# A change to a kernel

A Trainium2 kernel in raw Bass for eight cores. Each change is traced through the code before it is run; then its result is given, and at the end why.

## The inputs

From the reference program:

~~~python
D_MODEL = 1024
BATCH = 16
SEQ = 2048
DEPTH = 1
RET_HEADS = 4
RET_DK = 128
RET_DV = 256
RET_CHUNK = 128
NSA_HEADS = 8
NSA_KV_GROUPS = 2
NSA_GROUP_HEADS = NSA_HEADS // NSA_KV_GROUPS
NSA_DK = 64
CMP_BLOCK = 32
CMP_STRIDE = 16
CMP_HIDDEN = 256
SEL_BLOCK = 64
SEL_TOPK = 8
WINDOW = 512
D_FF = 2816
CONV_W = 3
EPS = 1e-6
NEG = -1e30
FORCE = 1e9
IN_SIZES = (RET_HEADS * RET_DK, RET_HEADS * RET_DK, RET_HEADS * RET_DV, RET_HEADS * RET_DV,
            NSA_HEADS * NSA_DK,
            NSA_KV_GROUPS * NSA_DK, NSA_KV_GROUPS * NSA_DK, NSA_KV_GROUPS * NSA_DK,
            NSA_KV_GROUPS * NSA_DK, NSA_KV_GROUPS * NSA_DK, NSA_KV_GROUPS * NSA_DK,
            3 * NSA_HEADS, D_MODEL, D_MODEL)
N_IN = sum(IN_SIZES)
def setup_inputs(seed: int = 0) -> dict:
    key = jax.random.key(seed)
    ks = jax.random.split(key, 24)
    f32 = jnp.float32
    def nrm(k, shape, fan_in):
        return jax.random.normal(k, shape, f32) * (fan_in ** -0.5)
    def gain(k, shape):
        return 1.0 + 0.01 * jax.random.normal(k, shape, f32)
    L = DEPTH
    return {
        "x": jax.random.normal(ks[0], (BATCH, SEQ, D_MODEL), f32),
        "norm_mix": gain(ks[1], (L, D_MODEL)),
        "w_in": nrm(ks[2], (L, D_MODEL, N_IN), D_MODEL),
        "ret_gn_g": gain(ks[3], (L, RET_HEADS * RET_DV)),
        "cmp_pos_k": 0.02 * jax.random.normal(ks[4], (L, CMP_BLOCK, NSA_DK), f32),
        "cmp_w1_k": nrm(ks[5], (L, CMP_BLOCK * NSA_DK, CMP_HIDDEN), CMP_BLOCK * NSA_DK),
        "cmp_b1_k": 0.01 * jax.random.normal(ks[6], (L, CMP_HIDDEN), f32),
        "cmp_w2_k": nrm(ks[7], (L, CMP_HIDDEN, NSA_DK), CMP_HIDDEN),
        "cmp_pos_v": 0.02 * jax.random.normal(ks[8], (L, CMP_BLOCK, NSA_DK), f32),
        "cmp_w1_v": nrm(ks[9], (L, CMP_BLOCK * NSA_DK, CMP_HIDDEN), CMP_BLOCK * NSA_DK),
        "cmp_b1_v": 0.01 * jax.random.normal(ks[10], (L, CMP_HIDDEN), f32),
        "cmp_w2_v": nrm(ks[11], (L, CMP_HIDDEN, NSA_DK), CMP_HIDDEN),
        "w_ret_o": nrm(ks[12], (L, RET_HEADS * RET_DV, D_MODEL), RET_HEADS * RET_DV),
        "w_nsa_o": nrm(ks[13], (L, NSA_HEADS * NSA_DK, D_MODEL), NSA_HEADS * NSA_DK),
        "w_out": nrm(ks[14], (L, D_MODEL, D_MODEL), D_MODEL),
        "norm_ffn": gain(ks[15], (L, D_MODEL)),
        "w_up": nrm(ks[16], (L, D_MODEL, 2 * D_FF), D_MODEL),
        "conv_w": nrm(ks[17], (L, CONV_W, D_FF), CONV_W),
        "conv_b": 0.01 * jax.random.normal(ks[18], (L, D_FF), f32),
        "w_down": nrm(ks[19], (L, D_FF, D_MODEL), D_FF),
        "norm_final": gain(ks[20], (D_MODEL,)),
    }
~~~

## The kernel

This version passes the check below. Parts that the changes do not touch are left out, as marked.

~~~python
import contextlib
import numpy as np
import ml_dtypes
import concourse.bass as bass
import concourse.mybir as mybir
from concourse.bass_utils import run_bass_kernel_spmd
F32 = mybir.dt.float32
BF16 = mybir.dt.bfloat16
ALU = mybir.AluOpType
AF = mybir.ActivationFunctionType
AXX = mybir.AxisListType.X
S_LEN = 2048
D = 1024
DFF = 2816
NFC = DFF // 128
EPS = 1e-6
N_IN = 6424
O_RQ, O_RK, O_RV, O_RG, O_NQ, O_KCR, O_VCR, O_KS, O_VS, O_KW, O_VW, O_NG, O_GA, O_GB = (
    0, 512, 1024, 2048, 3072, 3584, 3712, 3840, 3968, 4096, 4224, 4352, 4376, 5400)
TT = 256
NSEQ = 2
NTOK = NSEQ * S_LEN
NTL = NTOK // TT
TPS = S_LEN // TT
class Lane:
    def __init__(self, eng, own=None):
        self.e = eng
        self.seen = {}
        self.own = own
        self.n = 0
    def wait_ge(self, sem, value):
        if value > self.seen.get(sem.name, 0):
            self.seen[sem.name] = value
            self.e.wait_ge(sem, value)
    def settle(self, ins):
        self.n += 1
        ins.then_inc(self.own, 1)
        self.e.wait_ge(self.own, self.n)
def ordinals(order, *kinds):
    out = {}
    for lab in order:
        if lab[0] in kinds:
            out[lab] = len(out) + 1
    return out
def running(order, kinds, of):
    out = [0]
    for lab in order:
        if lab[0] in kinds:
            out.append(out[-1] + of.get(lab[0], 0))
    return out
# ... lines 51 to 98 left out
class Prog:
    def __init__(self):
        self.nc = bass.Bass("TRN2", target_bir_lowering=False)
        self.in_names = []
        self.uid = 0
    def din(self, name, shape, dt=F32):
        self.in_names.append(name)
        return self.nc.dram_tensor(name, list(shape), dt, kind="ExternalInput").ap()
    def sb(self, name, shape, dt):
        self.uid += 1
        return self.st.enter_context(self.nc.sbuf_tensor(f"s{self.uid}_{name}", list(shape), dt))
    def sem(self, name):
        return self.sst.enter_context(self.nc.semaphore(name))
    def build(self):
# ... lines 113 to 131 left out
        self.cd = {}
# ... lines 133 to 135 left out
        self.out = nc.dram_tensor("out", [NTOK, D], F32, kind="ExternalOutput").ap()
        self.x1_scr = nc.dram_tensor("x1_scr", [NTOK, D], F32, kind="Internal").ap()
        self.ma_scr = nc.dram_tensor("ma_scr", [128, 8 * NTOK], BF16, kind="Internal").ap()
        self.mav = self.ma_scr.rearrange("p (c n) -> p c n", c=8)
        self.hT_scr = nc.dram_tensor("hT_scr", [128, 8, NTOK], BF16, kind="Internal").ap()
        self.wup_scr = nc.dram_tensor("wup_scr", [NFC, 128, 2048], BF16, kind="Internal").ap()
        self.wdn_scr = nc.dram_tensor("wdn_scr", [DFF, D], BF16, kind="Internal").ap()
        self.k_scr = nc.dram_tensor("k_scr", [128, 4, NTOK], BF16, kind="Internal").ap()
        self.w1_scr = nc.dram_tensor("w1_scr", [2, 128, 4096], BF16, kind="Internal").ap()
        self.wnq_scr = nc.dram_tensor("wnq_scr", [128, 4096], BF16, kind="Internal").ap()
        self.wno_scr = nc.dram_tensor("wno_scr", [128, 4096], BF16, kind="Internal").ap()
        self.wgb_scr = nc.dram_tensor("wgb_scr", [128, 8192], BF16, kind="Internal").ap()
        self.wout_scr = nc.dram_tensor("wout_scr", [128, 8192], BF16, kind="Internal").ap()
        self.vs_scr = nc.dram_tensor("vs_scr", [128, NTOK // 128, 130], BF16, kind="Internal").ap()
        self.vw_scr = nc.dram_tensor("vw_scr", [128, NTOK // 128, 130], BF16, kind="Internal").ap()
        with contextlib.ExitStack() as st, contextlib.ExitStack() as sst:
            self.st, self.sst = st, sst
            self.banks = [st.enter_context(nc.psum_tensor(f"psf{i}", [128, 512], F32)) for i in range(7)]
# ... lines 154 to 171 left out
            with contextlib.ExitStack() as st2, nc.psum_tensor("psbA", [128, 1024], BF16) as self.psb:
# ... lines 173 to 175 left out
            with contextlib.ExitStack() as outer:
# ... lines 177 to 181 left out
                with contextlib.ExitStack() as st2, nc.psum_tensor("bank7", [128, 512], F32) as self.bank7:
                    self.st = st2
                    self.pass_b()
                with contextlib.ExitStack() as st2, nc.psum_tensor("psbF", [128, 1024], BF16) as self.psb:
# ... lines 186 to 189 left out
    def alloc_x(self, n):
        self.junk = self.sb("junk", [128, D], BF16)
        self.xt = [self.sb(f"xt{i}", [128, D], F32) for i in range(4)]
        self.xn = [self.sb(f"xn{i}", [128, D], BF16) for i in range(n)]
    def load(self, lane, n, dst, src):
        lane.wait_ge(self.s_load[n % 8], 16 * (n // 8))
        lane.e.dma_start(out=dst, in_=src).then_inc(self.s_load[n % 8], 16)
    def landed(self, lane, upto):
        for j in range(8):
            lane.wait_ge(self.s_load[j], 16 * ((upto - j + 7) // 8))
    def load_cr(self, eng, s, k):
        for g in range(2):
            src = self.k_scr.rearrange("p k n -> k p n")[k, g * 64:(g + 1) * 64, :]
            src = src[:, s * S_LEN:(s + 1) * S_LEN]
            eng.dma_start(out=self.CR[k][0:64, g, :], in_=src).then_inc(self.s_cr[s][k], 16)
            eng.dma_start(out=self.CR[k][64:128, g, :].rearrange("p (t x) -> p t x", t=TPS)[:, :, 0:240],
                          in_=src.rearrange("p (t x) -> p t x", t=TPS)[:, :, 16:256]).then_inc(self.s_cr[s][k], 16)
    def hidden(self, eng, bank, k, nch, pairs):
        cr = self.CR[k].rearrange("p g (t q c) -> p g t q c", t=TPS, q=16)
        dst = bank[:, 0:256].rearrange("p (g t c) -> p g t c", g=2, t=TPS)
        for p in pairs:
            w = self.w1s[k][:, p, nch * 128:(nch + 1) * 128]
            q = 2 * (p % 8)
            if p < 8:
                ins = eng.matmul(dst, lhsT=w, rhs=cr[:, :, :, q, :], start=(p == 0), stop=False, skip_group_check=True)
            else:
                eng.matmul(dst[:, :, :, 0:15], lhsT=w, rhs=cr[:, :, :, q, 1:16], start=False, stop=(p == 15), skip_group_check=True)
                ins = eng.matmul(dst[:, :, 0:TPS - 1, 15], lhsT=w, rhs=cr[:, :, 1:TPS, q, 0], start=False, stop=(p == 15), skip_group_check=True)
        return ins
    def pass_a(self):
# ... lines 220 to 248 left out
        R = self.sb("R", [128, 4, 256], F32)
        Rb = self.sb("Rb", [128, 4, 256], BF16)
        inT = self.sb("inT4", [128, 512], BF16)
        on = self.sb("on4", [128, D], F32)
        stt = self.sb("stt", [128, 4, 6], F32)
        mv = self.sb("mv", [128, 4, 4], F32)
        SG = self.SG
# ... lines 256 to 259 left out
        hidT = [self.sb(f"hidT{k}", [128, 2, 2, 127], BF16) for k in range(2)]
        def project(t):
            out = [("tr", t, 0), ("tr", t, 1)]
            out += [("q", t, 0), ("k", t, 0), ("q", t, 1), ("k", t, 1)]
            out += [("v", t, 0, 0), ("v", t, 0, 1), ("zt", t, 0), ("g", t, 0, 0), ("g", t, 0, 1)]
            out += [("v", t, 1, 0), ("v", t, 1, 1), ("zt", t, 1), ("g", t, 1, 0), ("g", t, 1, 1)]
            return out
        order = [("sq", k // 2, k % 2) for k in range(4)]
        halves = [project(t) for t in range(2)]
        for t in range(2):
            order += [("xn", t, 0), ("xn", t, 1)] + halves[t][0:6]
        for half in halves:
            order += half[6:9] + half[11:14]
        for half in halves:
            order += half[9:11] + half[14:16]
        for t in range(NTL):
            fill = []
            if 1 <= t < NTL - 1:
                fill += [("sq", t + 1, 0), ("sq", t + 1, 1)]
            fill += [("key", t, 0), ("key", t, 1), ("val", t, 0)]
            if 1 <= t < NTL - 1:
                fill += [("xn", t + 1, 0), ("xn", t + 1, 1)]
            ya = [("ya", t - 1, cc) for cc in range(4)] if t >= 1 else []
            if t >= 1:
                fill += [("rot", t - 1, 1)]
            fill += [("val", t, 1)] + ya[0:1]
            new = project(t + 1) if 1 <= t < NTL - 1 else []
            fill += new[0:1] + ya[1:3] + new[1:2] + ya[3:4] + [("ga", t, 0)] + new[2:]
            fill += [("ga", t, 1), ("rot", t, 0), ("ga", t, 2), ("ga", t, 3)]
            core = []
            for c in range(2):
                core += [("inner", t, c), ("mix", t, c), ("kv", t, c, 0), ("kv", t, c, 1), ("norm", t, c)]
            n = 0
            for i, lab in enumerate(core):
                order.append(lab)
                upto = ((i + 1) * len(fill) + len(core) - 1) // len(core)
                order += fill[n:upto]
                n = max(n, upto)
        t = NTL - 1
        order += [("pos", t, k, nch) for k in range(2) for nch in range(2)]
        for s in range(NSEQ):
            order += [("hid", t, s, k, nch) for k in range(2) for nch in range(2)] + [("cmp", t, s, k) for k in range(2)]
            if s == 0:
                order += [("rot", t, 1)] + [("ya", t, cc) for cc in range(4)]
        GEN = ("q", "k", "v", "g", "ga", "key", "val", "ya", "pos", "hid", "cmp")
        gi = ordinals(order, *GEN)
        gen_act = running(order, GEN, {"q": 1, "k": 1, "v": 1, "g": 1, "ga": 1, "key": 1, "val": 1, "hid": 1, "cmp": 1})
        gen_dve = running(order, GEN, {"q": 1, "g": 1, "ya": 1, "pos": 1})
        ti = ordinals(order, "tr", "rot", "zt")
        tr_act = running(order, ("tr", "rot", "zt"), {"tr": 1})
        tr_dve = running(order, ("tr", "rot", "zt"), {"rot": 1, "zt": 1})
        ki = ordinals(order, "kv")
        s_act, s_dve, s_pool = self.sem("r_act"), self.sem("r_dve"), self.sem("r_pool")
# ... lines 313 to 324 left out
        def pe_body(eng):
            pe = Lane(eng)
            def gen_bank(lab):
                i = gi[lab]
                if i > 3:
                    pe.wait_ge(s_ga, gen_act[i - 3])
                    pe.wait_ge(s_gd, gen_dve[i - 3])
                return gen[(i - 1) % 3]
            def tr_bank(lab):
                pe.wait_ge(s_ta, tr_act[ti[lab] - 1])
                pe.wait_ge(s_td, tr_dve[ti[lab] - 1])
            def h_ready(t):
                pe.wait_ge(s_ta, tr_act[ti[("tr", t, 1)]])
            pe.wait_ge(s_const, 32)
            for lab in order:
# ... lines 340 to 376 left out
                elif kind in ("ga", "ya"):
# ... lines 378 to 382 left out
                    else:
                        self.landed(pe, 12)
                        pe.wait_ge(s_td, tr_dve[ti[("rot", t, 1)]])
                        w, rhs = wro, roT
                    for dc in range(2):
# ... lines 388 to 473 left out
        def act_body(eng):
            act = Lane(eng, s_act)
            for lab in order:
# ... lines 477 to 486 left out
                elif kind == "tr":
                    sub = lab[2]
                    act.wait_ge(s_tr, ti[lab])
                    if t >= 2:
                        act.wait_ge(s_gen, gi[("ga", t - 2, 3)])
                        act.wait_ge(s_h[b], 16 * (t // 2))
                    eng.copy(out=hTs[b][:, :, sub * 128:(sub + 1) * 128], in_=psb[:].rearrange("p (k j) -> p k j", k=8)).then_inc(s_ta, 1)
# ... lines 494 to 510 left out
                elif kind == "ga":
                    cc = lab[2]
                    if t >= 1:
                        act.wait_ge(s_gd, gen_dve[gi[("ya", t - 1, cc)]])
                    eng.activation(out=sga[:, 2 * cc:2 * cc + 2, :], in_=bank[:, :].rearrange("p (a n) -> p a n", a=2), func=AF.Sigmoid).then_inc(s_ga, 1)
                elif kind == "key":
# ... lines 517 to 556 left out
        def dve_body(eng):
# ... lines 558 to 565 left out
            for lab in order:
# ... lines 567 to 594 left out
                elif kind == "g":
# ... lines 596 to 598 left out
                    if t >= 2:
                        dve.wait_ge(s_tr, ti[("rot", t - 2, 1)])
                    eng.tensor_tensor(out=sgs[b][:, c, half * 512:(half + 1) * 512], in0=sig[m % 2][:], in1=bank[:, :], op=ALU.mult).then_inc(s_gd, 1)
                elif kind == "inner":
# ... lines 603 to 642 left out
                elif kind == "rot":
                    c = lab[2]
                    dve.wait_ge(s_tr, ti[lab])
                    if t >= 1:
                        dve.wait_ge(s_gen, gi[("ya", t - 1, 3)])
                    eng.tensor_tensor(out=roT[:, :, c * 128:(c + 1) * 128], in0=psb[:].rearrange("p (k j) -> p k j", k=8),
                                      in1=gng[:].unsqueeze(2).to_broadcast([128, 8, 128]), op=ALU.mult).then_inc(s_td, 1)
                elif kind == "ya":
                    cc = lab[2]
                    dve.wait_ge(s_gen, gi[lab])
                    dve.wait_ge(s_ga, gen_act[gi[("ga", t, cc)]])
                    dve.wait_ge(s_st, 16 * t)
                    eng.tensor_tensor(out=maT[:, 2 * cc:2 * cc + 2, :], in0=sga[:, 2 * cc:2 * cc + 2, :], in1=bank[:, :].rearrange("p (a n) -> p a n", a=2), op=ALU.mult).then_inc(s_gd, 1)
        def pool_body(eng):
            pool = Lane(eng, s_pool)
            pool.settle(eng.memset(mhalf[:], -0.5))
            wi = self.w_in.rearrange("(k p) n -> p k n", p=128)
            wo = self.w_ret_o.rearrange("(k p) n -> p k n", p=128)
            wu = self.w_up.rearrange("(k p) (h f c) -> k h p f c", p=128, h=2, c=128)
            us = self.wup_scr.rearrange("f p (h k c) -> k h p f c", h=2, k=8)
            for i in range(6):
                self.load(pool, i, wr[:, :, i * 512:(i + 1) * 512], wi[:, :, i * 512:(i + 1) * 512])
            for lab in order:
                kind, t = lab[0], lab[1]
                if kind == "sq":
                    k = 2 * t + lab[2]
                    pool.wait_ge(s_sq, k + 1)
                    pool.settle(eng.tensor_scalar(out=ss[k % 4][:], in0=ss[k % 4][:], scalar1=EPS, scalar2=None, op0=ALU.add))
                    eng.tensor_tensor(out=ss[k % 4][:], in0=ss[k % 4][:], in1=mhalf[:, 0:1], op=ALU.pow).then_inc(s_rs, 1)
                    if k == 3:
                        for i, (c0, c1) in enumerate(((0, 512), (512, 792))):
                            self.load(pool, 6 + i, wkv[:, :, c0:c1], wi[:, :, O_KCR + c0:O_KCR + c1])
                        for i in range(2):
                            self.load(pool, 8 + i, wga[:, :, i * 512:(i + 1) * 512], wi[:, :, O_GA + i * 512:O_GA + (i + 1) * 512])
                        for i in range(2):
                            self.load(pool, 10 + i, wro[:, :, i * 512:(i + 1) * 512], wo[:, :, i * 512:(i + 1) * 512])
                    if 2 <= t < 10:
                        kc, h = t - 2, lab[2]
                        self.load(pool, 12 + 3 * kc + h, us[kc, h], wu[kc, h])
                        if h == 1:
                            rows = slice(kc * 352, (kc + 1) * 352)
                            self.load(pool, 14 + 3 * kc, self.wdn_scr[rows, :], self.w_down[rows, :])
                    if (t, lab[2]) == (10, 0):
                        for k in range(2):
                            for nch in range(2):
                                self.load(pool, self.w_c + 2 * k + nch, w2[k][:, nch, :], self.w2[k][nch * 128:(nch + 1) * 128, :])
                    elif (t, lab[2]) == (10, 1):
                        for k in range(2):
                            self.load(pool, self.w_c + 4 + k, self.w1_scr[k].rearrange("q (p n) -> q p n", p=16), self.w1[k].rearrange("(p q) n -> q p n", q=128))
                    elif t == 11:
                        g = lab[2]
                        for r in range(4):
                            col = O_NQ + (g * 4 + r) * 64
                            self.load(pool, self.w_c + 6 + 4 * g + r, self.wnq_scr.rearrange("p (k r g d) -> p k r g d", k=8, r=4, g=2)[:, :, r, g, :], wi[:, :, col:col + 64])
                    elif (t, lab[2]) == (12, 0):
                        self.load(pool, self.w_c + 14, self.wno_scr.rearrange("p (k n) -> p k n", k=4), self.w_nsa_o.rearrange("(k p) n -> p k n", p=128))
                    elif (t, lab[2]) == (12, 1):
                        self.load(pool, self.w_c + 15, self.wgb_scr.rearrange("p (k n) -> p k n", k=8), wi[:, :, O_GB:O_GB + D])
                    elif (t, lab[2]) == (13, 0):
                        self.load(pool, self.w_c + 16, self.wout_scr.rearrange("p (k n) -> p k n", k=8), self.w_out.rearrange("(k p) n -> p k n", p=128))
                elif kind == "kv" and lab[3] == 0:
                    n = 2 * t + lab[2]
                    pool.wait_ge(s_var, n + 1)
                    pool.settle(eng.tensor_scalar(out=mv[:, :, 2], in0=mv[:, :, 1], scalar1=EPS, scalar2=None, op0=ALU.add))
                    eng.tensor_tensor(out=mv[:, :, 2], in0=mv[:, :, 2], in1=mhalf[:, 0:4], op=ALU.pow).then_inc(s_std, 1)
            self.landed(pool, self.n_load)
        def sp_body(eng):
            sp = Lane(eng)
            for k in range(4):
                eng.dma_start(out=xt[k][:], in_=self.x[k * 128:(k + 1) * 128, :]).then_inc(s_x[k], 16)
                if k == 1:
                    for dst, src in ((gmix, self.g_mix_row), (ident, self.ident_d)):
                        eng.dma_start(out=dst[:], in_=src).then_inc(s_const, 16)
            for dst, src in ((xi, self.cd["c_xi"]), (zeta, self.cd["c_zeta"]), (dmt, self.cd["c_dmt"]), (gng, self.gng)):
                eng.dma_start(out=dst[:], in_=src).then_inc(s_con2, 16)
            for k in range(2):
                eng.dma_start(out=b1[k][:], in_=self.b1[k]).then_inc(s_c2, 16)
                eng.dma_start(out=posf[k][:], in_=self.posT[k]).then_inc(s_c2, 16)
            sp.wait_ge(s_one, 1)
            for s in range(NSEQ):
                for g in range(2):
                    eng.dma_start(out=self.KCM[s][g][(96, 32)[g]:(100, 36)[g], 0:127], in_=self.cd["c_caug"]).then_inc(self.s_kc, 16)
                    eng.dma_start(out=self.VCO[s][g][0:127, 64:97], in_=self.cd["c_ovl"]).then_inc(self.s_kc, 16)
            for lab in order:
                kind, t = lab[0], lab[1]
                b = t % 2
                ts = slice(t * TT, (t + 1) * TT)
                if lab == ("inner", NTL - 1, 0):
                    sp.wait_ge(s_gen, gi[("g", NTL - 1, 1, 1)])
                    self.landed(sp, self.n_load)
                    for b2 in range(2):
                        sp.wait_ge(s_kv[b2], 48 * 4)
                    for k in range(2):
                        eng.dma_start(out=self.w1s[k].rearrange("p q n -> p (q n)"), in_=self.w1_scr[k]).then_inc(self.s_w1, 16)
                        self.load_cr(eng, 0, k)
                    eng.dma_start(out=self.AR[:, 0:4096], in_=self.wnq_scr).then_inc(self.s_wn, 16)
                    eng.dma_start(out=self.AR[:, 4096:8192], in_=self.wno_scr).then_inc(self.s_wn, 16)
                elif lab in (("hid", NTL - 1, 0, 1, 0), ("rot", NTL - 1, 1)):
                    k = 0 if kind == "hid" else 1
                    sp.wait_ge(s_gen, gi[("hid", NTL - 1, 0, k, 1)])
                    for b2 in range(2):
                        sp.wait_ge(s_kv[b2], 48 * (NTL // 2))
                    self.load_cr(eng, 1, k)
                if kind == "sq" and t >= 2:
                    k = 2 * t + lab[2]
                    sp.wait_ge(s_xn, k - 3)
                    eng.dma_start(out=xt[k % 4][:], in_=self.x[k * 128:(k + 1) * 128, :]).then_inc(s_x[k % 4], 16)
                elif kind == "tr" and lab[2] == 1:
                    sp.wait_ge(s_ta, tr_act[ti[lab]])
                    eng.dma_start(out=self.hT_scr[:, :, ts], in_=hTs[b][:]).then_inc(s_h[b], 16)
                elif kind == "val" and lab[2] == 1:
                    sp.wait_ge(s_ga, gen_act[gi[lab]])
                    eng.dma_start(out=self.k_scr[:, :, ts], in_=kst[b][:]).then_inc(s_kv[b], 16)
                    eng.dma_start(out=self.vs_scr[:, 2 * t:2 * t + 2, :], in_=vst[b][:, 0, :, :, :].rearrange("p s g d -> p s (g d)")).then_inc(s_kv[b], 16)
                    eng.dma_start(out=self.vw_scr[:, 2 * t:2 * t + 2, :], in_=vst[b][:, 1, :, :, :].rearrange("p s g d -> p s (g d)")).then_inc(s_kv[b], 16)
                elif kind == "ya" and lab[2] == 3:
                    sp.wait_ge(s_gd, gen_dve[gi[lab]])
                    eng.dma_start(out=self.mav[:, :, ts], in_=maT[:]).then_inc(s_st, 16)
            sp.wait_ge(s_st, 16 * NTL)
            for b in range(2):
                sp.wait_ge(s_h[b], 16 * (NTL // 2))
                sp.wait_ge(s_kv[b], 48 * (NTL // 2))
        with nc.Block() as block:
            block.tensor(pe_body)
            block.scalar(act_body)
            block.vector(dve_body)
            block.gpsimd(pool_body)
            block.sync(sp_body)
    def at(self, n, sub):
        s, i = ((1, 15 - n), (0, n))[sub]
        return s, i, 16 * s + i
    def qev(self, n, rr):
        return ("qea" if rr == 0 else "qev", n, rr)
    def b_order(self):
        LA, RING = 3, 7
        SLACK = 0.3
        LAT = 0.2
        order, fin, free = [], {}, {"SP": 0.0, "PE": 0.0, "ACT": 0.0, "DVE": 0.0, "POOL": 0.0}
        waiting = []
        starts, ends = [], {}
        def settle_others(now):
            while True:
                best = None
                for w in waiting:
                    if all(f in fin for f in w[3]):
                        at = max([free[w[1]]] + [fin[f] for f in w[3]])
                        ready = max([0.0] + [fin[f] for f in w[3]])
                        if ready <= now and (best is None or ready < best[0]):
                            best = (ready, at, w)
                if best is None:
# ... lines 793 to 798 left out
        def ready_at(item):
            lab, us, follow, group, others = item
            f = list(follow)
            if group is not None and group not in ends:
                if len(starts) >= 3:
                    f.append(ends[starts[-3]])
            if any(x not in fin for x in f):
                return None
            return max([0.0] + [fin[x] for x in f])
        def take(item):
            lab, us, follow, group, others = item
            at = max(free["PE"], ready_at(item))
            settle_others(at)
            if group is not None and group not in ends:
                starts.append(group)
                ends[group] = group[1]
            order.append(lab)
            free["PE"] = at + us
            fin[lab] = at + us + LAT
            waiting.extend(others)
        def run(main, begin, end):
            kinds = [[list(main)], [list(s) for s in begin], [list(s) for s in end]]
            total = [max(1e-9, sum(i[1] for s in k for i in s)) for k in kinds]
            did = [0.0, 0.0, 0.0]
            while any(s for k in kinds for s in k):
                now = free["PE"]
                settle_others(now)
                heads = [(w, s) for w, k in enumerate(kinds) for s in k if s]
                ok = [(w, s, ready_at(s[0])) for w, s in heads]
                ok = [(w, s, r) for w, s, r in ok if r is not None]
                if not ok:
                    nxt = [max([0.0] + [fin[f] for f in w[3]]) for w in waiting if all(f in fin for f in w[3])]
                    free["PE"] = max(now, min(nxt)) + 1e-6
                    continue
                soon = [x for x in ok if x[2] + (SLACK if x[0] else 0.0) <= now]
                if soon:
                    pick = min(soon, key=lambda x: did[x[0]] / total[x[0]])
                else:
                    nxt = [max([0.0] + [fin[f] for f in w[3]]) for w in waiting if all(f in fin for f in w[3])]
                    nxt = [x for x in nxt if x > now]
                    pick = min(ok, key=lambda x: x[2])
                    if nxt and min(nxt) < pick[2]:
                        free["PE"] = min(nxt) + 1e-6
                        continue
                w, s, _ = pick
                did[w] += s[0][1]
                take(s.pop(0))
        def pairs_of(n):
            out = []
            for p in self.pairs[n]:
# ... lines 849 to 852 left out
                acc = p[:4]
                masked = j == i or (sel == 0 and i >= 4 and j == i - 4)
                prev = [("X",) + self.plist[m - 3]] if m >= 3 else []
                ring = [("C",) + self.plist[m - RING]] if m >= RING else []
# ... lines 857 to 888 left out
        def group(name, pieces, us, follow, engine, ev, ev_us, more=()):
            out = []
            for i in range(pieces):
                lab = name + (i,)
                last = i == pieces - 1
                others = [(ev, engine, ev_us, [lab])] + list(more) if last else []
                out.append((lab, us, follow if i == 0 else [], (name, ev), others))
            return out
# ... lines 897 to 951 left out
    def pass_b(self):
# ... lines 953 to 956 left out
        KD = (100, 128)
        QROW = (slice(0, 64), slice(64, 128))
        SROW = (slice(64, 96), slice(0, 32))
        AROW = (slice(96, 100), slice(32, 36))
        KST = [[self.KV0[:, g * S_LEN:(g + 1) * S_LEN] for g in range(2)], [self.sb(f"KST1{g}", [128, S_LEN], BF16) for g in range(2)]]
        KWT = [[self.KV0[:, (2 + g) * S_LEN:(3 + g) * S_LEN] for g in range(2)], [self.sb(f"KWT1{g}", [128, S_LEN], BF16) for g in range(2)]]
# ... lines 963 to 968 left out
        cmask = self.sb("cmask", [128, 2048], BF16)
        caus = self.sb("caus", [128, 128], BF16)
        far = self.sb("far", [128, 128], BF16)
        impB = self.sb("impB", [128, 512], BF16)
# ... lines 973 to 977 left out
        SELB = [self.sb(f"SELB{i}", [128, 96], BF16) for i in range(2)]
# ... lines 979 to 1007 left out
        GEN = {"q": 2, "gb": 2, "wo": 2, "no": 1, "otr": 1, "c_score": 1, "c_pi": 1, "c_po": 1, "c_selT": 1}
        gs, ge = {}, {}
        for lab in order:
# ... lines 1011 to 1016 left out
        reader = {"c_score": "c_exp", "c_pi": "c_imp", "c_po": "c_o", "c_selT": "c_sel", "gb": "gbev", "no": "noev", "wo": "woev", "otr": "otrev"}
        ga = ordinals(order, "c_exp", "qea", "gbev")
        gd = ordinals(order, "qev", "c_imp", "c_o", "c_sel", "noev", "woev", "otrev")
        cmi = ordinals(order, "c_mask")
        cti = ordinals(order, "c_top")
        noi = ordinals(order, "noev")
        mgi = ordinals(order, "merge")
        nsi = ordinals(order, "nso")
        gbi = ordinals(order, "gbev")
        at_noi = {v: k for k, v in noi.items()}
        last_pair = {n: max(pi[("A",) + p] for p in self.pairs[n]) for n in range(NTL)}
        s_act, s_dve = self.sem("a_act"), self.sem("a_dve")
        s_c, s_zero = self.sem("a_c"), self.sem("a_zero")
        s_h = [self.sem(f"a_h{i}") for i in range(3)]
        s_x = [self.sem(f"a_x{i}") for i in range(2)]
        s_m, s_wb = self.sem("a_m"), self.sem("a_wb")
        s_ks = [self.sem(f"a_ks{i}") for i in range(NSEQ)]
        s_qa = [self.sem(f"a_qa{i}") for i in range(2)]
        s_gen, s_ga, s_gd = self.sem("a_gen"), self.sem("a_ga"), self.sem("a_gd")
        s_cm, s_ct = self.sem("a_cm"), self.sem("a_ct")
        s_sc, s_exp, s_mask, s_pv = self.sem("a_sc"), self.sem("a_exp"), self.sem("a_mask"), self.sem("a_pv")
        s_fin, s_add, s_nso, s_mer = self.sem("a_fin"), self.sem("a_add"), self.sem("a_nso"), self.sem("a_mer")
        s_o = [self.sem(f"a_o{i}") for i in range(2)]
        def pe_body(eng):
            pe = Lane(eng)
            def gen_bank(g):
                i = gs[g]
                if i > 3:
                    was = g_list[i - 4]
                    ev = self.qev(*was[1:]) if was[0] == "q" else (reader[was[0]],) + was[1:]
                    if ev in ga:
                        pe.wait_ge(s_ga, ga[ev])
                    else:
                        pe.wait_ge(s_gd, gd[ev])
                return gen[(i - 1) % 3]
            def q_ready(n):
                pe.wait_ge(s_qa[n % 2], 64 * (n // 2 + 1))
                for rr in range(2):
                    ev = self.qev(n, rr)
                    if ev in ga:
                        pe.wait_ge(s_ga, ga[ev])
                    else:
                        pe.wait_ge(s_gd, gd[ev])
            pe.wait_ge(s_zero, 1)
            for lab in order:
                kind, n = lab[0], lab[1]
# ... lines 1063 to 1090 left out
                elif kind in ("c_pi", "c_po"):
                    sub = lab[2]
                    s, i, _ = self.at(n, sub)
                    nb = min(127, 8 * i + 8)
                    c0, c1 = (64, 97) if kind == "c_pi" else (0, 64)
                    bank = gen_bank(g_id)
# ... lines 1097 to 1102 left out
                    ins.then_inc(s_gen, 1)
                elif kind == "c_selT":
                    sub = lab[2]
                    bank = gen_bank(g_id)
                    pe.wait_ge(s_ct, cti[("c_top", n, sub)])
                    eng.matmul(bank[0:96, 0:128], lhsT=SELB[sub][:, :], rhs=ident[:, :], start=True, stop=True).then_inc(s_gen, 1)
                elif kind == "A":
                    _, _, sub, g, sel, j = lab
                    s = self.at(n, sub)[0]
                    p = pi[lab]
                    KT = (KST if sel else KWT)[s][g]
                    q_ready(n)
                    pe.wait_ge(s_ks[s], 16 * 12)
                    pe.wait_ge(s_gd, gd[("c_sel", n, sub)])
                    pe.wait_ge(s_exp, p - 3)
                    eng.matmul(scb[(p - 1) % 3][:, :].rearrange("p (r t) -> p r t", r=4), lhsT=KT[0:KD[g], j * 128:(j + 1) * 128],
                               rhs=QTs[b][g][0:KD[g], :, sub * 128:(sub + 1) * 128], start=True, stop=True).then_inc(s_sc, 1)
                elif kind == "C":
                    _, _, sub, g, sel, j = lab
                    s, i, _ = self.at(n, sub)
                    p = xi[("X",) + lab[1:]]
                    first, last = self.first[lab[1:5]] == lab[1:], self.last[lab[1:5]] == lab[1:]
                    d = di[("D",) + lab[1:5]]
                    V1 = (VS1 if sel else VW1)[s]
                    if first:
# ... lines 1128 to 1131 left out
                    for r in range(4):
                        ins = eng.matmul(acc[(d - 1) % 2][:, r * 65:(r + 1) * 65], lhsT=pe_[(p - 1) % 7][:, r * 128:(r + 1) * 128], rhs=V1[:, j, g, :],
                                         start=(first and r == 0), stop=last, skip_group_check=True)
                    ins.then_inc(s_pv, 1)
                elif kind == "otr":
# ... lines 1137 to 1187 left out
                    eng.activation(out=sgb[(m - 1) % 2][:], in_=gen[(gs[src] - 1) % 3][:, :], func=AF.Tanh, scale=0.5).then_inc(s_ga, 1)
                elif kind == "X":
                    p = xi[lab]
                    act.wait_ge(s_sc, p)
                    if p > 7:
                        act.wait_ge(s_pv, vi[("C",) + self.plist[p - 8]])
                    eng.activation(out=pe_[(p - 1) % 7][:], in_=scb[(p - 1) % 3][:, :], func=AF.Exp, scale=0.125).then_inc(s_exp, 1)
        def dve_body(eng):
            dve = Lane(eng, s_dve)
            for bb in range(2):
                for g in range(2):
                    eng.memset(QTs[bb][g][(64, 0)[g]:(96, 64)[g], :, :], 0.0)
            for s in range(NSEQ):
                eng.memset(KWT[s][0][64:96, :], 0.0)
                eng.memset(KWT[s][1][0:64, :], 0.0)
                eng.memset(KST[s][1][32:64, :], 0.0)
            for k in range(2):
                ins = eng.memset(SELB[k][:], 0.0)
            ins.then_inc(s_zero, 1)
            for lab in order:
                kind, n = lab[0], lab[1]
                b = n % 2
                if kind == "qev":
                    rr = lab[2]
                    src = ("q", n, rr)
                    bank = gen[(gs[src] - 1) % 3]
                    dve.wait_ge(s_gen, ge[src])
                    if n >= 2:
                        dve.wait_ge(s_sc, last_pair[n - 2])
                    for g in range(2):
                        ins = eng.tensor_copy(out=QTs[b][g][QROW[g], 2 * rr:2 * rr + 2, :], in_=bank[QROW[g], :].rearrange("p (a n) -> p a n", a=2))
                    ins.then_inc(s_gd, 1)
                elif kind == "c_mask":
                    sub = lab[2]
                    i = self.at(n, sub)[1]
                    nb = min(127, 8 * i + 8)
                    pe3 = cpe[sub][0:nb, :, :].rearrange("p g (r t) -> p (g r) t", r=4)
                    dve.wait_ge(s_c, 64)
                    for g in range(2):
                        dve.wait_ge(s_ga, ga[("c_exp", n, sub, g)])
                    eng.tensor_tensor(out=pe3, in0=pe3, in1=cmask[0:nb, i * 128:(i + 1) * 128].unsqueeze(1).to_broadcast([nb, 8, 128]), op=ALU.mult).then_inc(s_cm, 1)
                elif kind == "c_imp":
                    sub = lab[2]
# ... lines 1231 to 1298 left out
                elif kind == "noev":
                    cc = lab[2]
                    src, m = ("no", n, cc), noi[lab]
                    dve.wait_ge(s_gen, ge[src])
                    dve.wait_ge(s_ga, ga[("gbev", n, cc)])
                    dve.wait_ge(s_mer, m - 2)
                    eng.scalar_tensor_tensor(out=tmb[(m - 1) % 2][:], in0=sgb[(gbi[("gbev", n, cc)] - 1) % 2][:], scalar=1.0, in1=gen[(gs[src] - 1) % 3][:, :],
                                             op0=ALU.add, op1=ALU.mult).then_inc(s_gd, 1)
                elif kind == "woev":
                    sub, half = lab[2], lab[3]
                    src = ("wo", n, sub, half)
                    k = 2 * n + sub
                    xs = xt[k % 2][:, half * 512:(half + 1) * 512]
                    dve.wait_ge(s_gen, ge[src])
                    dve.wait_ge(s_x[k % 2], 16 * (k // 2 + 1))
                    eng.tensor_tensor(out=xs, in0=xs, in1=gen[(gs[src] - 1) % 3][:, :], op=ALU.add).then_inc(s_gd, 1)
        def pool_body(eng):
            pool = Lane(eng)
            for lab in order:
                kind, n = lab[0], lab[1]
                b = n % 2
                if kind == "S":
                    _, _, sub, g, sel = lab
                    d = di[("D",) + lab[1:]]
                    dst = ONSs[b][sub][:, g * 4:(g + 1) * 4, :]
                    pool.wait_ge(s_fin, d)
                    pool.wait_ge(s_gd, gd[("c_o", n, sub)])
                    pool.wait_ge(s_add, si[lab] - 1)
                    eng.tensor_tensor(out=dst, in0=dst, in1=ft[(d - 1) % 2][:], op=ALU.add).then_inc(s_add, 1)
                elif kind == "nso":
                    sub = lab[2]
                    pool.wait_ge(s_add, si[("S", n, sub, 1, 1)])
                    if n >= 1:
                        pool.wait_ge(s_gen, ge[("otr", n - 1, sub)])
                    eng.tensor_copy(out=nso[:, sub, :], in_=ONSs[b][sub][:].rearrange("p h d -> p (h d)")).then_inc(s_nso, 1)
                elif kind == "merge":
                    cc = lab[2]
                    m = noi[("noev", n, cc)]
                    pool.wait_ge(s_gd, gd[("noev", n, cc)])
                    pool.wait_ge(s_m, 32 * (n + 1))
                    eng.tensor_tensor(out=maT[:, cc:cc + 2, :], in0=tmb[(m - 1) % 2][:].rearrange("p (a n) -> p a n", a=2), in1=maT[:, cc:cc + 2, :], op=ALU.add).then_inc(s_mer, 1)
        def sp_body(eng):
            sp = Lane(eng)
            def load_keys(s, g, KT, d):
                src = self.k_scr.rearrange("p k n -> k p n")[d, g * 64:(g + 1) * 64, :]
                eng.dma_start(out=KT[s][g][QROW[g], :], in_=src[:, s * S_LEN:(s + 1) * S_LEN]).then_inc(s_ks[s], 16)
                eng.dma_start(out=KT[s][g][AROW[g], :], in_=self.cd["c_kaug"]).then_inc(s_ks[s], 16)
                if KT is KST:
                    eng.dma_start(out=KT[s][g][SROW[g], :], in_=self.cd["c_ehot"]).then_inc(s_ks[s], 16)
            def load_values(s, V, scr):
                eng.dma_start(out=V[s][:].rearrange("p k g d -> p k (g d)"), in_=scr[:, s * 16:(s + 1) * 16, :]).then_inc(s_ks[s], 16)
            def halves(dst, scr, n, sem):
                for sub in range(2):
                    c0 = self.at(n, sub)[2] * 128
                    eng.dma_start(out=dst[:, :, sub * 128:(sub + 1) * 128], in_=scr[:, :, c0:c0 + 128]).then_inc(sem, 16)
            def positions(n):
                for sub in range(2):
                    c0 = self.at(n, sub)[1] * 128
                    for g in range(2):
                        eng.dma_start(out=QTs[n % 2][g][AROW[g], :, sub * 128:(sub + 1) * 128], in_=qaug[g * 4:(g + 1) * 4, :, c0:c0 + 128]).then_inc(s_qa[n % 2], 16)
            halves(hTs[0], self.hT_scr, 0, s_h[0])
            sp.wait_ge(s_zero, 1)
            positions(0)
            eng.dma_start(out=cmask[0:127, :], in_=self.cd["c_cmask"]).then_inc(s_c, 16)
            for dst, src in ((caus, "c_caus"), (far, "c_far"), (impB, "c_impB")):
                eng.dma_start(out=dst[:], in_=self.cd[src]).then_inc(s_c, 16)
            for s in (1, 0):
                for g in range(2):
                    load_keys(s, g, KWT, 3)
                    load_keys(s, g, KST, 2)
                load_values(s, VW1, self.vw_scr)
                load_values(s, VS1, self.vs_scr)
            halves(hTs[1], self.hT_scr, 1, s_h[1])
            eng.dma_start(out=wgb[:].rearrange("p k n -> p (k n)"), in_=self.wgb_scr).then_inc(s_wb, 16)
            eng.dma_start(out=wout[:].rearrange("p k n -> p (k n)"), in_=self.wout_scr).then_inc(s_wb, 16)
            for lab in order:
                kind, n = lab[0], lab[1]
                if kind == "ldw":
                    for f in (2 * n - 8, 2 * n - 7):
                        eng.dma_start(out=self.wups[f], in_=self.wup_scr[f]).then_inc(self.s_wf[f], 16)
                elif kind == "ldx":
                    sub = lab[2]
                    r0 = self.at(n, sub)[2] * 128
                    sp.wait_ge(s_o[sub], 16 * n)
                    eng.dma_start(out=xt[sub][:], in_=self.x[r0:r0 + 128, :]).then_inc(s_x[sub], 16)
                elif kind == "ldm":
                    if n >= 1:
                        sp.wait_ge(s_gen, ge[("wo", n - 1, 1, 1)])
                    halves(maT, self.mav, n, s_m)
                elif kind == "ldh" and n >= 2:
                    if n >= 3:
                        sp.wait_ge(s_gen, ge[("gb", n - 3, 6)])
                        sp.wait_ge(s_gen, ge[("q", n - 3, 1)])
                    halves(hTs[n % 3], self.hT_scr, n, s_h[n % 3])
                elif kind == "ldq" and n >= 1:
                    if n >= 2:
                        sp.wait_ge(s_sc, last_pair[n - 2])
                    positions(n)
                elif kind == "woev":
                    sub = lab[2]
                    r0 = self.at(n, sub)[2] * 128
                    if gd[lab] == max(gd[("woev", n, sub, h)] for h in range(2)):
                        sp.wait_ge(s_gd, gd[lab])
                        eng.dma_start(out=self.x1_scr[r0:r0 + 128, :], in_=xt[sub][:]).then_inc(s_o[sub], 16)
            for k in range(2):
                sp.wait_ge(s_o[k], 16 * NTL)
        with nc.Block() as block:
            block.tensor(pe_body)
# ... lines 1407 to 1410 left out
    def pass_f(self):
# ... lines 1412 to 1457 left out
        for lab in order:
# ... lines 1459 to 1464 left out
        for lab in order:
# ... lines 1466 to 1475 left out
        s_act, s_dve, s_pool = self.sem("f_act"), self.sem("f_dve"), self.sem("f_pool")
        s_c, s_g = self.sem("f_c"), self.sem("f_g")
# ... lines 1478 to 1485 left out
            def bank(lab):
                m = bank_of[lab]
                if m >= 7:
                    pe.wait_ge(s_rd, done[m - 7])
                return banks[m % 7]
# ... lines 1491 to 1520 left out
        def act_body(eng):
            act = Lane(eng, s_act)
            for lab in order:
# ... lines 1524 to 1535 left out
                elif kind == "conv":
                    fc = lab[2]
                    pa = banks[bank_of[("a", t, fc)] % 7]
                    act.wait_ge(s_c, 48)
                    act.wait_ge(s_a, ui[("up", t, fc)])
                    if t >= 1:
# ... lines 1542 to 1562 left out
        def pool_body(eng):
            pool = Lane(eng, s_pool)
            for lab in order:
                if lab[0] in ("sq", "fsq"):
                    k = 2 * lab[1] + lab[2]
                    v = ss[k % 4] if lab[0] == "sq" else fss[k % 2]
                    pool.wait_ge(s_sq, pi[lab])
                    pool.settle(eng.tensor_scalar(out=v[:], in0=v[:], scalar1=EPS, scalar2=None, op0=ALU.add))
                    eng.tensor_tensor(out=v[:], in0=v[:], in1=mhalf[:, 0:1], op=ALU.pow).then_inc(s_rs, 1)
        def dve_body(eng):
            dve = Lane(eng, s_dve)
            for lab in order:
# ... lines 1575 to 1582 left out
                elif kind == "conv":
                    fc = lab[2]
                    pa = banks[bank_of[("a", t, fc)] % 7]
                    t1 = t1r[(xi[lab] - 1) % 3]
                    dve.wait_ge(s_c, 48)
                    dve.wait_ge(s_t1, xi[lab])
                    dve.settle(eng.scalar_tensor_tensor(out=t1[:], in0=pa[:, 1:1 + TT], scalar=cw[:, fc * 3 + 1:fc * 3 + 2], in1=t1[:], op0=ALU.mult, op1=ALU.add))
# ... lines 1590 to 1607 left out
        def sp_body(eng):
# ... lines 1609 to 1612 left out
            for dst, src in ((cw, self.convw), (cb, self.convb), (gfin, self.g_fin)):
                eng.dma_start(out=dst[:], in_=src).then_inc(s_c, 16)
            for fc in range(8, NFC):
                eng.dma_start(out=wups[fc], in_=self.wup_scr[fc]).then_inc(self.s_wf[fc], 16)
# ... lines 1617 to 1620 left out
            for lab in order:
                kind, t = lab[0], lab[1]
                if kind == "sq" and t >= 1:
                    k = 2 * t + lab[2]
                    sp.wait_ge(s_ob, k - 3)
                    eng.dma_start(out=xt[k % 4][:], in_=self.x1_scr[k * 128:(k + 1) * 128, :]).then_inc(s_x[k % 4], 16)
                elif kind == "fin":
                    k = 2 * t + lab[2]
                    sp.wait_ge(s_ob, k + 1)
                    eng.dma_start(out=self.out[k * 128:(k + 1) * 128, :], in_=osb[k % 2][:]).then_inc(s_o[k % 2], 16)
            for i in range(2):
                sp.wait_ge(s_o[i], 16 * NTL)
        with nc.Block() as block:
            block.tensor(pe_body)
# ... lines 1635 to 1668 left out
_CACHE = {}
# ... lines 1670 to 1685 left out
~~~

## The check

Each version is built for the chip and then run in the instruction-level simulator with its race detector on. The run must end, and the outputs must be finite and agree with the reference within bounds. A version can fail by a data race, a semaphore race, a deadlock, NaN or inf, wrong values, a read of memory that it has not written, or a refusal by the build. The simulator fills memory that was never written with NaN and refuses most reads of bytes that still belong to an earlier tile. The race detector takes semaphore waits and drains, with what follows from them, as order. Queue order serves between TensorE's matmuls and transposes, except in the row-tile case below; on another engine it does not order a compute instruction's write after an earlier compute instruction's read, whatever the distance. It also counts as data races, when nothing orders them, two engines on one PSUM bank and 32-partition quadrant, reads included; two matmuls from different row tiles of one tiling mode into one bank and quadrant; and two Pool instructions in which different Q7 cores both read or both write the same 16 partitions, the cores being counted from each operand's start partition. A wait on an engine's compute instruction covers its earlier compute instructions. Most reads of SBUF or PSUM bytes last written under another tensor's name are refused, padding included.

## Change 1, to the kernel above

~~~diff
--- before.py
+++ after.py
@@ -276,16 +276,16 @@
             fill = []
             if 1 <= t < NTL - 1:
                 fill += [("sq", t + 1, 0), ("sq", t + 1, 1)]
-            fill += [("key", t, 0), ("key", t, 1), ("val", t, 0)]
-            if 1 <= t < NTL - 1:
+            fill += [("key", t, 0), ("val", t, 0), ("val", t, 1)]
+            if t >= 1:
+                fill += [("rot", t - 1, 1)]
+            fill += [("key", t, 1)]
+            new = project(t + 1) if 1 <= t < NTL - 1 else []
+            if new:
                 fill += [("xn", t + 1, 0), ("xn", t + 1, 1)]
             ya = [("ya", t - 1, cc) for cc in range(4)] if t >= 1 else []
-            if t >= 1:
-                fill += [("rot", t - 1, 1)]
-            fill += [("val", t, 1)] + ya[0:1]
-            new = project(t + 1) if 1 <= t < NTL - 1 else []
-            fill += new[0:1] + ya[1:3] + new[1:2] + ya[3:4] + [("ga", t, 0)] + new[2:]
-            fill += [("ga", t, 1), ("rot", t, 0), ("ga", t, 2), ("ga", t, 3)]
+            fill += ya[0:1] + new[0:1] + ya[1:3] + new[1:2] + ya[3:4] + [("ga", t, 0)] + new[2:] + [("ga", t, 1)]
+            fill += [("rot", t, 0), ("ga", t, 2), ("ga", t, 3)]
             core = []
             for c in range(2):
                 core += [("inner", t, c), ("mix", t, c), ("kv", t, c, 0), ("kv", t, c, 1), ("norm", t, c)]
@@ -750,7 +750,7 @@
                 elif kind == "tr" and lab[2] == 1:
                     sp.wait_ge(s_ta, tr_act[ti[lab]])
                     eng.dma_start(out=self.hT_scr[:, :, ts], in_=hTs[b][:]).then_inc(s_h[b], 16)
-                elif kind == "val" and lab[2] == 1:
+                elif kind == "key" and lab[2] == 1:
                     sp.wait_ge(s_ga, gen_act[gi[lab]])
                     eng.dma_start(out=self.k_scr[:, :, ts], in_=kst[b][:]).then_inc(s_kv[b], 16)
                     eng.dma_start(out=self.vs_scr[:, 2 * t:2 * t + 2, :], in_=vst[b][:, 0, :, :, :].rearrange("p s g d -> p s (g d)")).then_inc(s_kv[b], 16)
@@ -775,6 +775,7 @@
         return ("qea" if rr == 0 else "qev", n, rr)
     def b_order(self):
         LA, RING = 3, 7
+        AHEAD = (1.0, 0.7, 1.0)
         SLACK = 0.3
         LAT = 0.2
         order, fin, free = [], {}, {"SP": 0.0, "PE": 0.0, "ACT": 0.0, "DVE": 0.0, "POOL": 0.0}
@@ -832,7 +833,7 @@
                     continue
                 soon = [x for x in ok if x[2] + (SLACK if x[0] else 0.0) <= now]
                 if soon:
-                    pick = min(soon, key=lambda x: did[x[0]] / total[x[0]])
+                    pick = min(soon, key=lambda x: did[x[0]] / total[x[0]] * AHEAD[x[0]])
                 else:
                     nxt = [max([0.0] + [fin[f] for f in w[3]]) for w in waiting if all(f in fin for f in w[3])]
                     nxt = [x for x in nxt if x > now]
@@ -1026,7 +1027,8 @@
         at_noi = {v: k for k, v in noi.items()}
         last_pair = {n: max(pi[("A",) + p] for p in self.pairs[n]) for n in range(NTL)}
         s_act, s_dve = self.sem("a_act"), self.sem("a_dve")
-        s_c, s_zero = self.sem("a_c"), self.sem("a_zero")
+        s_c, s_zero, s_pool = self.sem("a_c"), self.sem("a_zero"), self.sem("a_pool")
+        s_kz = [self.sem(f"a_kz{i}") for i in range(NSEQ)]
         s_h = [self.sem(f"a_h{i}") for i in range(3)]
         s_x = [self.sem(f"a_x{i}") for i in range(2)]
         s_m, s_wb = self.sem("a_m"), self.sem("a_wb")
@@ -1112,6 +1114,7 @@
                     p = pi[lab]
                     KT = (KST if sel else KWT)[s][g]
                     q_ready(n)
+                    pe.wait_ge(s_kz[s], 1)
                     pe.wait_ge(s_ks[s], 16 * 12)
                     pe.wait_ge(s_gd, gd[("c_sel", n, sub)])
                     pe.wait_ge(s_exp, p - 3)
@@ -1197,13 +1200,12 @@
             for bb in range(2):
                 for g in range(2):
                     eng.memset(QTs[bb][g][(64, 0)[g]:(96, 64)[g], :, :], 0.0)
-            for s in range(NSEQ):
-                eng.memset(KWT[s][0][64:96, :], 0.0)
-                eng.memset(KWT[s][1][0:64, :], 0.0)
-                eng.memset(KST[s][1][32:64, :], 0.0)
             for k in range(2):
                 ins = eng.memset(SELB[k][:], 0.0)
             ins.then_inc(s_zero, 1)
+            eng.memset(KWT[1][0][64:96, :], 0.0)
+            eng.memset(KST[1][1][32:64, :], 0.0)
+            eng.memset(KWT[1][1][0:64, :], 0.0).then_inc(s_kz[1], 1)
             for lab in order:
                 kind, n = lab[0], lab[1]
                 b = n % 2
@@ -1313,7 +1315,10 @@
                     dve.wait_ge(s_x[k % 2], 16 * (k // 2 + 1))
                     eng.tensor_tensor(out=xs, in0=xs, in1=gen[(gs[src] - 1) % 3][:, :], op=ALU.add).then_inc(s_gd, 1)
         def pool_body(eng):
-            pool = Lane(eng)
+            pool = Lane(eng, s_pool)
+            pool.settle(eng.memset(KWT[0][0][64:96, :], 0.0))
+            pool.settle(eng.memset(KST[0][1][32:64, :], 0.0))
+            eng.memset(KWT[0][1][0:64, :], 0.0).then_inc(s_kz[0], 1)
             for lab in order:
                 kind, n = lab[0], lab[1]
                 b = n % 2
@@ -1342,7 +1347,6 @@
             def load_keys(s, g, KT, d):
                 src = self.k_scr.rearrange("p k n -> k p n")[d, g * 64:(g + 1) * 64, :]
                 eng.dma_start(out=KT[s][g][QROW[g], :], in_=src[:, s * S_LEN:(s + 1) * S_LEN]).then_inc(s_ks[s], 16)
-                eng.dma_start(out=KT[s][g][AROW[g], :], in_=self.cd["c_kaug"]).then_inc(s_ks[s], 16)
                 if KT is KST:
                     eng.dma_start(out=KT[s][g][SROW[g], :], in_=self.cd["c_ehot"]).then_inc(s_ks[s], 16)
             def load_values(s, V, scr):
@@ -1357,10 +1361,10 @@
                     for g in range(2):
                         eng.dma_start(out=QTs[n % 2][g][AROW[g], :, sub * 128:(sub + 1) * 128], in_=qaug[g * 4:(g + 1) * 4, :, c0:c0 + 128]).then_inc(s_qa[n % 2], 16)
             halves(hTs[0], self.hT_scr, 0, s_h[0])
+            eng.dma_start(out=cmask[0:127, :], in_=self.cd["c_cmask"]).then_inc(s_c, 16)
             sp.wait_ge(s_zero, 1)
             positions(0)
-            eng.dma_start(out=cmask[0:127, :], in_=self.cd["c_cmask"]).then_inc(s_c, 16)
-            for dst, src in ((caus, "c_caus"), (far, "c_far"), (impB, "c_impB")):
+            for dst, src in ((impB, "c_impB"), (caus, "c_caus"), (far, "c_far")):
                 eng.dma_start(out=dst[:], in_=self.cd[src]).then_inc(s_c, 16)
             for s in (1, 0):
                 for g in range(2):
@@ -1368,6 +1372,10 @@
                     load_keys(s, g, KST, 2)
                 load_values(s, VW1, self.vw_scr)
                 load_values(s, VS1, self.vs_scr)
+                sp.wait_ge(s_kz[s], 1)
+                for g in range(2):
+                    for KT in (KWT, KST):
+                        eng.dma_start(out=KT[s][g][AROW[g], :], in_=self.cd["c_kaug"]).then_inc(s_ks[s], 16)
             halves(hTs[1], self.hT_scr, 1, s_h[1])
             eng.dma_start(out=wgb[:].rearrange("p k n -> p (k n)"), in_=self.wgb_scr).then_inc(s_wb, 16)
             eng.dma_start(out=wout[:].rearrange("p k n -> p (k n)"), in_=self.wout_scr).then_inc(s_wb, 16)
~~~

### Trace

1. The hunks, in order.
 - Pass A `fill`: key/val become key0, val0, val1, then `("rot", t - 1, 1)`, key1, the xn pair, ya. Touches the three `gen` banks, the `psb` bank, `kst`, `vst`, `roT`.
 - Pass A SP: the `k_scr`/`vs_scr`/`vw_scr` store moves from val 1 to key 1 (`s_ga`, `s_kv[b]`).
 - `b_order`: `AHEAD` weights the pick in `run`.
 - Pass B semaphores: `s_pool`, `s_kz[0..1]` added.
 - PE "A": `pe.wait_ge(s_kz[s], 1)` added.
 - DVE: key memsets for s=1 go after the `s_zero` increment; those for s=0 leave DVE.
 - Pool: three memsets of `KWT[0]`/`KST[0]`, two settled, the last raising `s_kz[0]`.
 - SP: the `c_kaug` DMA leaves `load_keys`; the `cmask` DMA precedes the `s_zero` wait; constant order changes; four `AROW` DMAs per s follow a wait on `s_kz[s]`.

2. Pass A, trips by hand. t=0: `ya` and `new` are empty, so fill is key0, val0, val1, key1, ga0, ga1, rot(0,0), ga2, ga3. t=5: sq(6,0), sq(6,1), key0, val0, val1, rot(4,1), key1, xn(6,0), xn(6,1), ya(4,0), tr(6,0), ya(4,1), ya(4,2), tr(6,1), ya(4,3), ga(5,0), the 14 remaining labels of `project(6)`, ga1, rot(5,0), ga2, ga3. That is 33 labels over 10 core items. t=15: `new` is empty and there is no xn. `if new:` holds on exactly the old trips 1..14. No label is lost or doubled.

3. Do the generic banks still rotate correctly? `gi`, `gen_act` and `gen_dve` are rebuilt from `order`, and `gen_bank` waits for counts through entry i-3. Key and val each count one on ACT and none on DVE. The counts follow the permuted list, and every engine loops over that list, so the bank reuse stays ordered.

4. Can the store leave before its data? It now waits `gen_act[gi[lab]]` with lab key 1. In t=5 the order key0, val0, val1, key1 puts all four ACT evacuations at or below that count, and ACT raises `s_ga` once for each. Had the trigger stayed at val 1, key 1 of `kst` would have been missed; the moved condition prevents that. The reuse wait on `kst`/`vst` is in ACT lines left out. Key 0 remains the first of the four and key 1 follows key 0. Later reads are covered by totals: `load_cr` for s=0 waits 48*4 on each `s_kv`, which is t=0..7, and for s=1 48*8; those stores precede them in the SP list.

5. Is rot(t-1,1) too early? For t=5, `upto` after inner is ceil(33/10)=4 and after mix 7, so rot(4,1) is issued after mix(5,0) and before norm(5,0), which is core item 4. Its source, norm(4,1), is the last core item of t=4. So it follows its producer. The PE lines naming the producer's wait are left out. On `psb`, `tr_bank` waits all earlier tr/rot/zt evacuations by the new `ti`, so single-bank reuse holds.

6. `roT`: DVE rot(4,1) waits `gi[("ya", 3, 3)]`, in t=4's fill. ya(4,0) waits `tr_dve[ti[("rot", 4, 1)]]`, issued four labels later. rot(5,0) waits ya(4,3), earlier in the same fill. For `sgs`, g(6) waits `ti[("rot", 4, 1)]`, also earlier. For `hTs`, tr(6,0) waits ga(4,3), in the prior fill and the last generic reader of that buffer. xn and sq keep their order, and SP's `s_xn` wait of k-3 at sq(6,0), k=12, asks for 9, i.e. xn 0..8, all through t=4. Every quoted wait names an earlier label, so no cycle arises here.

7. Weights: could val0 read unlanded `wkv`? Loads 6 and 7 fill it, and the PE wait is among lines left out. Key 0 still goes first; whether the wait sits at key or is shared with val cannot be seen, so nothing is concluded against it.

8. `AHEAD = (1.0, 0.7, 1.0)` scales one comparison key only. `ok` still needs every follow in `fin`, the ring limit `ends[starts[-3]]` stays, and `while any(s ...)` still drains main, begin and end before `run` returns. So only interleaving inside a phase changes. All ordinals and the banks come from the resulting list. QTs: qev for n waits `last_pair[n - 2]`; `hTs[n % 3]` waits gb(n-3,6) and q(n-3,1); `maT` waits wo(n-1,1,1); `noev` waits `s_mer` m-2; X waits the C of `self.plist[p - 8]`. These are explicit, not dependent on pace. Several DVE and ACT waits of pass B are left out.

9. Key rows. g=0: `QROW` 0:64, `SROW` 64:96, `AROW` 96:100, `KD` 100. g=1: `QROW` 64:128, `SROW` 0:32, `AROW` 32:36, `KD` 128. Memsets cover KWT g0 64:96, KWT g1 0:64, KST g1 32:64. KST g0 gets 64:96 from `c_ehot`. Every contracted row therefore has a writer.

10. May the early DMAs overlap a memset? KWT g0: 0:64 against 64:96, disjoint. KWT g1: 64:128 against 0:64, disjoint. KST g1: 64:128 and 0:32 against 32:64, disjoint. Only `AROW` 32:36 of g1 overlaps, in both KWT and KST, and those DMAs come after `sp.wait_ge(s_kz[s], 1)`.

11. Does one increment cover three memsets? For s=1 the increment is on the last DVE memset, and a wait on an engine's compute instruction covers its earlier compute instructions. For s=0, Pool settles the first two and attaches the increment to the third. The Trainium skill's GPSIMD page warns that consecutive Pool instructions do not order the Q7 cores; the settles answer that, and the three targets are different column ranges of `KV0` anyway. The Pool targets are SBUF, legal for that engine. The later Pool instructions touch other buffers.

12. Count of `s_ks[s]`: KWT one and KST two per g gives 6, two value loads give 8, four `AROW` DMAs give 12. PE waits 16*12, the full total, so no partial count is relied upon. PE's direct wait on `s_kz[s]` also orders the zero rows of KWT g0, which no DMA overlaps.

13. Does removing key memsets from `s_zero` strip another wait? `s_zero` still covers QTs and SELB; SP's `positions(0)` and PE wait on it. The key rows have `s_kz` instead. A hang is excluded: the DVE and Pool memsets wait on nothing but Pool's own settles, so SP always passes both.

14. Constants: `cmask` rows are written by no memset, so leaving the `s_zero` wait behind is harmless. The printed reader waits `s_c` 64, all four DMAs, whatever their order. Three extra semaphores are a small growth. Pool writes under `KV0`, the same name as the DMA and PE accesses.

15. Weighing: no fault follows from the printed lines. The riskiest new access is the `AROW` DMA over bytes just zeroed by another engine, closed by `sp.wait_ge(s_kz[s], 1)`; next is the key/val store, closed by its move to key 1. The residue is unseen waits under the altered interleavings. The forecast is a pass.

Verdict before the run: it passes the check (chance of passing: 88 in 100).

### Result

The version passed the check. It also gave the right result on a Trainium2 chip.

## Why change 1 passed

A near version failed with a data race:

~~~text
RaceCondition: Serialization hazard (Pool instruction with Q7 core 0 writing SBUF partitions 32-47 then Pool instruction with Q7 core 2 writing SBUF partitions 32-47): the earlier instruction is Pool instruction #188 and engine Pool is only synchronized with Pool instructions through #186 when the current instruction issues; two Q7 cores both reading, or both writing, the same 16 SBUF partitions at the same time can corrupt data and hang the Pool engine (seen on trn2 hardware). Make the Pool engine wait for the earlier instruction's completion before it issues the current one.
Earlier instruction:
[cut]
~~~

From that version to this one (the hunks that bear on the fault; 4 others are left out):

~~~diff
--- before.py
+++ after.py
@@ -1027,5 +1028,6 @@
         last_pair = {n: max(pi[("A",) + p] for p in self.pairs[n]) for n in range(NTL)}
         s_act, s_dve = self.sem("a_act"), self.sem("a_dve")
-        s_c, s_zero, s_kz = self.sem("a_c"), self.sem("a_zero"), self.sem("a_kz")
+        s_c, s_zero, s_pool = self.sem("a_c"), self.sem("a_zero"), self.sem("a_pool")
+        s_kz = [self.sem(f"a_kz{i}") for i in range(NSEQ)]
         s_h = [self.sem(f"a_h{i}") for i in range(3)]
         s_x = [self.sem(f"a_x{i}") for i in range(2)]
@@ -1202,4 +1204,7 @@
                 ins = eng.memset(SELB[k][:], 0.0)
             ins.then_inc(s_zero, 1)
+            eng.memset(KWT[1][0][64:96, :], 0.0)
+            eng.memset(KST[1][1][32:64, :], 0.0)
+            eng.memset(KWT[1][1][0:64, :], 0.0).then_inc(s_kz[1], 1)
             for lab in order:
                 kind, n = lab[0], lab[1]
@@ -1311,9 +1316,8 @@
                     eng.tensor_tensor(out=xs, in0=xs, in1=gen[(gs[src] - 1) % 3][:, :], op=ALU.add).then_inc(s_gd, 1)
         def pool_body(eng):
-            pool = Lane(eng)
-            for s in (1, 0):
-                eng.memset(KWT[s][0][64:96, :], 0.0)
-                eng.memset(KST[s][1][32:64, :], 0.0)
-                eng.memset(KWT[s][1][0:64, :], 0.0).then_inc(s_kz, 1)
+            pool = Lane(eng, s_pool)
+            pool.settle(eng.memset(KWT[0][0][64:96, :], 0.0))
+            pool.settle(eng.memset(KST[0][1][32:64, :], 0.0))
+            eng.memset(KWT[0][1][0:64, :], 0.0).then_inc(s_kz[0], 1)
             for lab in order:
                 kind, n = lab[0], lab[1]
~~~

The version holds where Pool zeroes overlapping partitions. `KST[0][1][32:64]` starts at partition 32, so Q7 core 0 writes 32-47; `KWT[0][1][0:64]` starts at 0, so core 2 writes 32-47. Likewise core 1 and then core 3 write 48-63. `pool.settle(eng.memset(KST[0][1][32:64], 0.0))`, printed with the trailing `, :`, raises `s_pool` and waits for that completion before the third memset issues.

The near version issued all six memsets from Pool with `pool = Lane(eng)` and no wait. Its message reports core 0, then core 2, writing 32-47, with the earlier instruction #188 and Pool synchronized only through #186. The pair is `KST[s][1][32:64]` followed by `KWT[s][1][0:64]`: of the six memsets only the first starts at partition 32, and the second is issued next with no wait; the message as cut does not name s. This version gives s=1 to DVE and settles the first two s=0 memsets.

The deciding rule comes from the message: in two Pool instructions, different Q7 cores must not write the same 16 partitions without a Pool completion wait or an explicit drain between them. The GPSIMD page of the Trainium skill supports the basis: consecutive Pool instructions are no barrier between cores. Separate `s_kz` semaphores keep the completions of the two engines apart, and SP's wait orders the `AROW` writes after the zeroing.

The trace in hindsight. Step 11 decided it: "the settles answer that" is right. Its extra reason, "different column ranges of `KV0` anyway", is false as a safeguard: the KST and second KWT targets share partitions 32-63, on different cores. Step 2's "33 labels" is false: t=5 has 34, though the `upto` values 4 and 7 stay. Step 6's "four labels later" is false in `order`: `kv` also falls between, so it is five. The result settles the doubts in steps 5, 7 and 8, which rested on left-out lines, for this check's run. The trace named no fault.

To carry over. When memsets move to Pool, map each operand's partitions to Q7 cores from its own start partition, and check for a completion wait or an explicit drain between two instructions whose different cores write the same 16 partitions, even in different columns.
